# A change to a kernel

A Trainium2 kernel in raw Bass. Each change is traced through the code before it is run; then its result is given, and at the end why.

## The inputs

From the reference program:

~~~python
D_MODEL = 1024
BATCH = 1
SEQ = 512
DEPTH = 2
N_EVEN = (DEPTH + 1) // 2
N_ODD = DEPTH // 2
RMS_EPS = 1e-6
D_FF = 2816
MAX_POS_OFFSET = 1024
GLA_HEADS = 4
GLA_DK = 128
GLA_DV = 256
GLA_QK = GLA_HEADS * GLA_DK
GLA_V = GLA_HEADS * GLA_DV
GLA_GATE_RANK = 16
GLA_GATE_NORMALIZER = 16.0
GLA_CHUNK = 64
SSM_HEADS = 16
SSM_HEADDIM = 64
SSM_DINNER = SSM_HEADS * SSM_HEADDIM
SSM_GROUPS = 4
SSM_DSTATE = 128
SSM_CONV = 4
SSM_CHUNK = 64
SSM_CONV_DIM = SSM_DINNER + 2 * SSM_GROUPS * SSM_DSTATE
AB_SPLITS = (GLA_QK, GLA_QK, GLA_V, GLA_V, GLA_GATE_RANK, SSM_DINNER, SSM_CONV_DIM, SSM_HEADS)
AB_IN = sum(AB_SPLITS)
AB_CAT = GLA_V + SSM_DINNER
MLA_HEADS = 8
MLA_Q_RANK = 384
MLA_KV_RANK = 256
MLA_NOPE = 128
MLA_ROPE = 64
MLA_V = 128
MLA_QK = MLA_NOPE + MLA_ROPE
MLA_DOWN = MLA_Q_RANK + MLA_KV_RANK + MLA_ROPE
ROPE_THETA = 10000.0
ATTN_BLOCK = 128
kernel_name = "hybrid_gla_ssd_mla_macaron"
~~~

The reference program's inputs, by name, type and shape:

~~~text
x: float32 [1, 512, 1024]
positions: int32 [1, 512]
ffn1_pre_norm: float32 [2, 1024]
ffn1_w_gate: float32 [2, 1024, 2816]
ffn1_w_up: float32 [2, 1024, 2816]
ffn1_w_down: float32 [2, 2816, 1024]
ffn1_post_norm: float32 [2, 1024]
mix_pre_norm: float32 [2, 1024]
mix_post_norm: float32 [2, 1024]
ffn2_pre_norm: float32 [2, 1024]
ffn2_w_gate: float32 [2, 1024, 2816]
ffn2_w_up: float32 [2, 1024, 2816]
ffn2_w_down: float32 [2, 2816, 1024]
ffn2_post_norm: float32 [2, 1024]
ab_w_in: float32 [1, 1024, 6176]
gla_w_gate2: float32 [1, 16, 512]
gla_b_gate2: float32 [1, 512]
gla_norm: float32 [1, 256]
ssm_conv_w: float32 [1, 4, 2048]
ssm_conv_b: float32 [1, 2048]
ssm_dt_bias: float32 [1, 16]
ssm_a_log: float32 [1, 16]
ssm_d: float32 [1, 16]
ssm_norm: float32 [1, 1024]
ab_w_out: float32 [1, 2048, 1024]
mla_w_down: float32 [1, 1024, 704]
mla_q_norm: float32 [1, 384]
mla_w_uq: float32 [1, 384, 1536]
mla_kv_norm: float32 [1, 256]
mla_w_ukv: float32 [1, 256, 2048]
mla_w_o: float32 [1, 1024, 1024]
~~~

## The kernel

This version passes the check below. Parts that the changes do not touch are left out, as marked.

~~~python
from contextlib import ExitStack
import numpy as np
import concourse.bass as bass
from concourse import mybir
F32 = mybir.dt.float32
F32R = mybir.dt.float32r
I32 = mybir.dt.int32
U8 = mybir.dt.uint8
ALU = mybir.AluOpType
ACT = mybir.ActivationFunctionType
AX_X = mybir.AxisListType.X
ds = bass.ds
P = 128
T = 512
NC = T // P
D = 1024
DK = D // P
F = 2816
FT = F // P
EPS = 1e-6
N_FFN = 4
N_SUB = 6
EVEN, ODD = 1, 4
GH, GDV = 4, 256
RANK = 16
SPANS = (64, 32, 16, 8, 4, 2, 1)
SH, SV, SG = 16, 64, 4
# ... lines 28 to 34 stand in the diff
FIRST = ("gate_up0", "qk_small", "gate_up1", "gate_up2", "latent", "gate_up3")
LAST = ("down0", "even_out", "down1", "down2", "odd_out", "down3")
SCORE_SCALE = (P + ROPE) ** -0.5
PAIRS = FT // 2
GROUPS = (PAIRS + 1) // 2
HALF_T = T // 2
def plan_down():
    order = []
    for m in range(GROUPS):
        order += [(name, m) for name in (("M1", "M6", "M5") if m == GROUPS - 1 else ("M6", "M5", "M1"))]
    for m in range(GROUPS - 2):
        order += [("M7", m), ("M3", m)]
    order += [(name, m) for name in ("M7", "M3") for m in (GROUPS - 2, GROUPS - 1)]
    return order + [("M4", m) for m in range(GROUPS)] + [("M2", m) for m in range(GROUPS)]
DOWN = plan_down()
DOWN_AT = {item: n for n, item in enumerate(DOWN)}
WEIGHT_ROW = {"M1": 0, "M3": 2, "M2": 3}
SUM_ROW = {"M5": 0, "M7": 1, "M6": 2, "M4": 3}
UNIT = {"M1": 0, "M5": 1, "M6": 2, "M4": 0, "M2": 1, "M7": 2, "M3": 3}
BANK = {"M1": 6, "M2": 6, "M6": 2, "M7": 2, "M4": 2, "M5": 4, "M3": 4}
PHASE_A = 3 * GROUPS
# ... lines 56 to 65 stand in the diff
TURN = (TURN_1, TURN_2, 2 * np.pi - TURN_1 - TURN_2)
PI_BELOW = float(np.nextafter(np.float32(np.pi), np.float32(0)))
def plan_stages():
    ffn = [[(f"gate_up{f}", 2 * FT), (f"down{f}", len(DOWN))] for f in range(N_FFN)]
    groups = [stage for g in range(SG) for stage in ((f"xbc{g}", 4), (f"z{g}", 2))]
    even = [("qk_small", 2 * GH + 1), ("vg", 16)] + groups + [("even_out", 16)]
    odd = [("latent", 6), ("up", 9), ("odd_out", 8)]
    stages, first = {}, 0
    for name, slots in ffn[0] + even + ffn[1] + ffn[2] + odd + ffn[3]:
        stages[name] = (first, slots)
        first += slots
    return stages, first
def plan_ring(stages, total):
    inner = set()
    for name in ["qk_small", "vg", "latent", "up"] + [name for g in range(SG) for name in (f"xbc{g}", f"z{g}")]:
        inner |= set(range(stages[name][0], sum(stages[name])))
    for name, count in (("even_out", 6), ("odd_out", 4)):
        inner |= set(range(stages[name][0], stages[name][0] + count))
    user, buffer, before = [None] * RING, [], []
# ... lines 85 to 95 left out
    at = {}
# ... lines 97 to 126 left out
def build_trunk(nc, dram, sums, spilled, out):
    stages, total_slots = plan_stages()
    buffer_of, slot_before = plan_ring(stages, total_slots)
    norms = plan_norms()
    first_slot = [stages[name][0] for name in FIRST] + [total_slots]
    last_slot = [stages[name][0] for name in LAST]
    half_slots = [stages[name][1] // 2 for name in LAST]
    tail_slot = [last_slot[s] + 2 * half_slots[s] - TAIL for s in range(N_SUB)]
    with ExitStack() as ctx:
        def sb(name, shape, dt=F32):
            return ctx.enter_context(nc.sbuf_tensor(name, shape, dt))
        def sem(name):
            return ctx.enter_context(nc.semaphore(name))
# ... lines 140 to 142 left out
        ident = sb("ident", [P, P])
        ones = sb("ones", [P, P])
        stats = sb("stats", [P, 8, N_SUB + 1, NC])
        x = sb("x", [P, NC, D])
        raw = [sb(f"raw{r}", [P, D]) for r in range(RAW)]
        w_hi = [sb(f"w_hi{r}", [P, D], F32R) for r in range(INNER)]
        w_lo = [sb(f"w_lo{r}", [P, D], F32R) for r in range(INNER)]
        temps, = parts(("temps", 8, T, F32))
        for r in range(INNER, RING):
            w_hi.append(sb(f"w_hi{r}", [P, D], F32R))
            w_lo.append(sb(f"w_lo{r}", [P, D], F32R))
        scaled = [temps[:, b, :] for b in range(2)]
        other = [temps[:, 2 + b, :] for b in range(2)]
        square_sum = temps[:, 4, :]
        diag = other[1].rearrange("p (c t) -> p c t", c=NC)
        late_rows, = parts(("late_rows", 2, T, F32))
        gain_pre = sb("gain_pre", [P, D])
        early_rows, = parts(("early_rows", 2, T, F32))
        gain_post = sb("gain_post", [P, D])
        SSF0, SSF1, MEANF, RF, SSX0, SSX1, MEANX, RX = range(8)
        def stat(what, b, c):
            return stats[:, what, b, c:c + 1]
        AROWS = 2 * FT
        normed, update = parts(("normed", DK, T, F32), ("update", DK, T, F32))
        h_hi = sb("h_hi", [P, DK, T], F32R)
        h_lo = sb("h_lo", [P, DK, T], F32R)
        cat, = parts(("cat", AROWS, T, F32R))
        o_lo, _, o_hi = parts(("o_lo", MH, T, F32R), ("before_o_hi", 4, T, F32), ("o_hi", MH, T, F32R))
# ... lines 171 to 177 stand in the diff
        rstd_col = sb("rstd_col", [P, NC])
        minus_half = sb("minus_half", [P, NC])
        conv_w = mixer_cols[:, 0:64].rearrange("p (i k) -> p i k", k=4)
        conv_b = mixer_cols[:, 64:80]
        gla_bias = mixer_cols[:, 80:84]
        gla_gain = mixer_cols[:, 84:86]
        ssm_gain = mixer_cols[:, 94:102]
        dt_bias = mixer_cols[0:DT_ROWS, 102:103]
        a_log = mixer_cols[0:DT_ROWS, 103:104]
        head_one = mixer_cols[0:DT_ROWS, 110:126]
        head_cum = mixer_cols[0:DT_ROWS, 126:142]
        source_scale, source_bias = mixer_cols[0:DT_ROWS, 142:143], mixer_cols[0:DT_ROWS, 143:144]
        latent_gain = mixer_cols[:, 104:109]
        inv_freq = mixer_cols[:, 109:110]
        def rows(region, at, count=1):
            return region[:, at:at + count, :].rearrange("p r t -> p (r t)")
        def squares_before(b, what, c):
            if b == 0:
                return 2 * c + 2
            order = ["F0", "X0", "F1", "X1", "F2", "X2", "F3", "X3"]
            at = order[:order.index(f"{what}{c}") + 1]
            if b == N_SUB:
                return 8 + 16 * (b - 1) + NC + c + 1
            return 8 + 16 * (b - 1) + NC + sum(2 if name[0] == "X" else 1 for name in at)
        chunks_before = [sum(1 if r in FFN_OF else NC - 1 for r in range(s)) for s in range(N_SUB)]
# ... lines 203 to 212 stand in the diff
        def four(row):
            return row.rearrange("p (k t) -> p k t", k=4)
        V_ROWS, G_ROWS, Q, K, LOG_A, SMALL = 0, 8, 16, 20, 24, 28
        CAT_HEAD, CAT_GROUP = (30, 34, 0, 8), (4, 12, None, 20)
        Z_ROWS = (28, 29, 42, 43)
        cat_hi_row = [CAT_HEAD[h] + m for h in range(GH) for m in range(2)]
        cat_lo_row = [CAT_HEAD[h] + 2 + m for h in range(GH) for m in range(2)]
        for g in range(SG):
            cat_hi_row += list(Z_ROWS[:2]) if g == 2 else [CAT_GROUP[g], CAT_GROUP[g] + 1]
            cat_lo_row += list(Z_ROWS[2:]) if g == 2 else [CAT_GROUP[g] + 2, CAT_GROUP[g] + 3]
        small, dt_rows, far1, far2, exp_cum = [rows(a_rows, n)[0:DT_ROWS, :] for n in (SMALL, 29, 43, 38, 39)]
        cum_early = rows(a_rows, 42)[0:DT_ROWS, :]
        gate2 = rows(a_rows, 32)
        HALF_P = P // 2
        MASKS = len(SPANS) * HALF_P + P
        masks_in = rows(a_rows, 34, 2)[:, 0:MASKS]
# ... lines 229 to 292 left out
        gain_pre_in, gain_post_in = sem("gain_pre_in"), sem("gain_post_in")
        x_in = [sem(f"x_in{c}") for c in range(NC)]
        consts_made, gain_row_in, gain_spread = sem("consts_made"), sem("gain_row_in"), sem("gain_spread")
        raw_in = [sem(f"raw_in{r}") for r in range(RAW)]
        hi_done, lo_done = sem("hi_done"), sem("lo_done")
        slot_done, chunk_done = sem("slot_done"), sem("chunk_done")
        square_done = sem("square_done")
        update0_done, update1_done = sem("update0_done"), sem("update1_done")
        meanf_ready, rf_ready = sem("meanf_ready"), sem("rf_ready")
        x_ready = sem("x_ready")
        meanx_ready, rx_ready = sem("meanx_ready"), sem("rx_ready")
        normed_ready, turned = sem("normed_ready"), sem("turned")
        h_hi_ready, h_lo_ready = sem("h_hi_ready"), sem("h_lo_ready")
        sums_ready, mean_ready, rstd_col_ready = sem("sums_ready"), sem("mean_ready"), sem("rstd_col_ready")
        diag_ready, spread_ready, rstd_ready = sem("diag_ready"), sem("spread_ready"), sem("rstd_ready")
        silu_done = sem("silu_done")
# ... lines 309 to 315 stand in the diff
        e1_done, v_done, u2_done = sem("e1_done"), sem("v_done"), sem("u2_done")
        c22_done, u3_done, c12_done = sem("c22_done"), sem("u3_done"), sem("c12_done")
        c21_done, c11_done = sem("c21_done"), sem("c11_done")
        def uses(f, j, ring):
            return f * len(range(j % ring, PAIRS, ring)) + j // ring
        dve_step, act_step, stored = sem("dve_step"), sem("act_step"), sem("stored")
        tile_taken, small_taken, vg_taken, z_taken = sem("tile_taken"), sem("small_taken"), sem("vg_taken"), sem("z_taken")
        tokens_done = sem("tokens_done")
        conv_started, conv_step, conv_done = sem("conv_started"), sem("conv_step"), sem("conv_done")
        x_silu, bc_silu = sem("x_silu"), sem("bc_silu")
        decay_logits, logit_ready, softplus_ready = sem("decay_logits"), sem("logit_ready"), sem("softplus_ready")
        log_a_ready = sem("log_a_ready")
        gla_diff, gla_decay, gla_factors = sem("gla_diff"), sem("gla_decay"), sem("gla_factors")
        gla_products, gla_merged, states_ready = sem("gla_products"), sem("gla_merged"), sem("states_ready")
        keys_turned, keys_taken = sem("keys_turned"), sem("keys_taken")
        gla_out, head_squares, head_gated, head_turned = sem("gla_out"), sem("head_squares"), sem("head_gated"), sem("head_turned")
# ... lines 332 to 353 left out
        up_first = stages["up"][0]
        tile_signals, tiles_inside = [], 0
        for kind, _, m, at, _ in odd_tiles:
            end = at + {"k": KR, "q": QR, "v": KR * NC}[kind] - 1
            if end == up_end[end // 8] and (kind != "v" or m == NC - 1):
                tile_signals.append((slot_done, up_first + end // 8 + 1))
# ... lines 360 to 364 left out
        stream = stages["vg"][0]
        DECAY_BANKS = (4, 5, 5, 4)
        INNER_END = last_slot[EVEN] + 6
        @block.sync
        def _(sp):
            def load(n, src):
                if n >= RAW:
                    sp.wait_ge(lo_done, n - RAW + 1)
                sp.dma_start(raw[n % RAW][:, :], src[:, :]).then_inc(raw_in[n % RAW], 16)
            def load_pair(n, f, name, m):
                if name in SUM_ROW:
                    for j in range(2 * m, min(2 * m + 2, PAIRS)):
                        sp.wait_ge(job_out[j % 2], 16 * (uses(f, j, 2) + 1))
                source, row = (sums[f], SUM_ROW[name]) if name in SUM_ROW else (dram[f"w_down{f}"], WEIGHT_ROW[name])
                count = min(2, PAIRS - 2 * m)
# ... lines 380 to 402 stand in the diff
                sp.wait_ge(normed_ready, 8 * s)
                if s == EVEN + 1:
                    sp.wait_ge(group_turned, 2 * SG)
                sp.dma_start(gain_pre[:, :], dram["gains"][s:s + 1, :].to_broadcast([P, D])).then_inc(gain_pre_in, 16)
            def load_gain_post(s):
                if s:
                    sp.wait_ge(update1_done, NC * s)
                if s == EVEN:
                    sp.wait_ge(group_turned, 2 * SG)
                sp.dma_start(gain_post[:, :], dram["gains"][N_SUB + s:N_SUB + s + 1, :].to_broadcast([P, D])).then_inc(gain_post_in, 16)
            load_x(0)
            load_x(1)
            load(0, dram["w_gate_up0"][0])
            load(1, dram["w_gate_up0"][1])
            load_x(2)
            load(2, dram["w_gate_up0"][2])
            load_x(3)
            for s in range(N_SUB):
                names = [n for n in stages if first_slot[s] <= stages[n][0] < first_slot[s + 1]]
                for name in names:
                    first, slots = stages[name]
                    for n in range(RAW if first == 0 else 0, slots):
                        if name.startswith("down"):
# ... lines 426 to 442 stand in the diff
                            load_gain_post(s)
            for c in range(NC):
                for half in range(2):
                    sp.wait_ge(x_ready, 8 * (N_SUB - 1) + 2 * c + half + 1)
                    sp.dma_start(out[c * P:c * P + P, half * T:half * T + T], x[:, c, half * T:half * T + T]).then_inc(stored, 16)
            sp.wait_ge(stored, 16 * 2 * NC)
        @block.gpsimd
        def _(pool):
            nc.gpsimd.memset(ones[:, :], 1.0).then_inc(consts_made, 1)
            nc.gpsimd.memset(minus_half[:, :], -0.5).then_inc(consts_made, 1)
            pool.wait_ge(consts_made, 2)
            def split_low(n):
                pool.wait_ge(lo_done, n)
                pool.wait_ge(hi_done, n + 1)
                nc.gpsimd.tensor_tensor(w_lo[buffer_of[n]][:, :], raw[n % RAW][:, :],
                                        w_hi[buffer_of[n]][:, :].bitcast(F32), ALU.subtract).then_inc(lo_done, 1)
            def split_some(name, start, stop):
                for n in range(start, stop):
                    split_low(stages[name][0] + n)
# ... lines 462 to 483 left out
                    split_some("up", 1, 5)
                    power(norms["q_latent"], rstd_q)
                    split_some("up", 5, 9)
                    split_some("odd_out", 0, INNER)
        @block.scalar
        def _(act):
            steps = [0]
            def after(ins):
                steps[0] += 1
                ins.then_inc(act_step, 1)
                act.wait_ge(act_step, steps[0])
            def copy(to, source, scale=1.0):
                return nc.scalar.activation(to, source, ACT.Copy, scale=scale)
            def split_high(n):
                act.wait_ge(raw_in[n % RAW], 16 * (n // RAW + 1))
# ... lines 499 to 504 stand in the diff
                squares[0] += 1
                if n >= 2:
                    act.wait_ge(square_done, n - 1)
                to_junk = four(junk[n % 2][:, :]) if len(source.shape) == 3 else junk[n % 2][:, :]
                nc.scalar.activation(to_junk, source, ACT.Square, scale=1.0 / 32.0, accum_out=to).then_inc(square_done, 1)
            def square0(b, c):
                if b - 1 in FFN_OF:
                    f = FFN_OF[b - 1]
                    act.wait_ge(c22_done if c < 2 else c12_done, 2 * f + c % 2 + 1)
                    mean_square(chunk(update, c, 1), stat(SSF0, b, c))
                    return
                act.wait_ge(slot_done, last_slot[b - 1] + half_slots[b - 1])
                mean_square(ps[:, c, :], stat(SSF0, b, c))
            def wait_chunk(b, c):
                if c < NC - 1:
                    act.wait_ge(chunk_done, chunks_before[b - 1] + c + 1)
                else:
                    act.wait_ge(slot_done, first_slot[b])
            def square1(b, c):
                if b - 1 in FFN_OF:
                    act.wait_ge(c21_done if c < 2 else c11_done, 2 * FFN_OF[b - 1] + c % 2 + 1)
# ... lines 526 to 540 left out
            def boundary(b):
                first = first_slot[b]
# ... lines 543 to 563 left out
                if b - 1 in FFN_OF:
# ... lines 565 to 567 left out
                if b - 1 in FFN_OF:
# ... lines 569 to 575 left out
                if b == ODD:
                    act.dma_start(angle[0].bitcast(I32), dram["positions"].to_broadcast([P, T])).then_inc(odd_in, 16)
                    act.dma_start(causal, dram["causal"]).then_inc(odd_in, 16)
                    act.dma_start(turn_mat, dram["turn"]).then_inc(odd_in, 16)
# ... lines 580 to 587 left out
            def out_stage(s, n, done=0):
                for j in range(done, max(2 * half_slots[s] - TAIL, half_slots[s] + 1)):
                    stop = min(last_slot[s] + j + 1 + RING, first_slot[s + 1] + 2, total_slots)
                    while n < stop and (slot_before[n] is None or slot_before[n] <= last_slot[s] + j):
                        split_high(n)
                        n += 1
                    if j == half_slots[s]:
                        for c in range(NC):
                            square0(s + 1, c)
                assert n == min(first_slot[s + 1] + 2, total_slots), (s, n, first_slot[s + 1])
            def ffn(f, s):
                first = first_slot[s]
                for tile in range(FT):
                    j, odd_tile = divmod(tile, 2)
                    act.wait_ge(slot_done, first + 2 * tile + 1)
                    if tile >= 2:
                        act.wait_ge(a_ready, FT * f + tile - 1)
                    nc.scalar.activation(silu_rows[odd_tile], ps[:, (4 + 2 * tile) % 8, :], ACT.Silu).then_inc(silu_done, 1)
                    split_high(first + 2 * tile + RING)
                    split_high(first + 2 * tile + 1 + RING)
# ... lines 608 to 616 stand in the diff
                        for c in range(2):
                            copy(chunk(update, 2 + c, 0), four(ps[:, BANK["M1"] + c, :])).then_inc(e1_done, 1)
                    stop = min(at + k + 1 + RING, total_slots)
                    while n < stop and slot_before[n] <= at + k:
                        split_high(n)
                        n += 1
                    for j in range(PAIRS):
                        if k == REFINED_AFTER[j]:
                            act.wait_ge(back_in[j % 4], 16 * (uses(f, j, 4) + 1))
# ... lines 626 to 631 stand in the diff
                    if k == C12_AFTER + 2:
                        square0(s + 1, 2)
                        square0(s + 1, 3)
                assert n == min(first_slot[s + 1], total_slots), (s, n, first_slot[s + 1])
            def even():
                first = first_slot[EVEN]
                upcoming = {"slot": first + 4, "block": 0, "tile": 0, "z": 0, "x": 0, "bc": 0}
                def take(n):
                    act.wait_ge(slot_done, first + n + 1)
                    h, is_query = (n - 1) // 2, n % 2 == 1
                    copy(rows(a_rows, (Q if is_query else K) + h), ps[:, qk_bank(n), :],
                         float(P) ** -0.5 if is_query else 1.0).then_inc(tile_taken, 1)
                def split_to(place):
                    while upcoming["slot"] < min(stream + place // 8 + 4, INNER_END):
                        split_high(upcoming["slot"])
                        upcoming["slot"] += 1
                def wait_tokens(block, c, slots):
                    if c < NC - 1:
                        act.wait_ge(tokens_done, 3 * block + c + 1)
                    else:
                        act.wait_ge(slot_done, slots)
                def take_blocks(place):
                    while upcoming["block"] < 4 and 32 * (upcoming["block"] + 1) <= place:
# ... lines 655 to 662 left out
                def take_z(place):
                    while upcoming["z"] < SG and gates_end[upcoming["z"]] <= place:
                        g = upcoming["z"]
                        for half in range(2):
                            if half:
                                act.wait_ge(slot_done, stream + gates_end[g] // 8)
# ... lines 669 to 672 left out
                def conv_to(place):
                    while upcoming["tile"] < 16 and tile_end[upcoming["tile"]] <= place:
                        n = upcoming["tile"]
                        of = conv_column(n)
                        act.wait_ge(slot_done, stream + tile_end[n] // 8)
# ... lines 678 to 694 left out
                def clear(place):
                    take_blocks(place)
                    conv_to(place)
                    take_z(place)
                def keep_up(place):
                    clear(place)
                    for g in range(SG):
                        if tile_end[4 * g + 1] + 3 <= place:
                            silu_x(g)
                        if tile_end[4 * g + 3] + 3 <= place:
                            silu_bc(g)
                    split_to(place)
# ... lines 707 to 837 left out
            def odd():
                first = first_slot[ODD]
                def take_latent(n):
                    act.wait_ge(slot_done, first + n + 1)
# ... lines 842 to 930 left out
            act.dma_start(gain_row, dram["gains"][0:1, :]).then_inc(gain_row_in, 16)
            act.dma_start(ident[:, :], dram["ident"]).then_inc(consts_in, 16)
            for s in range(N_SUB):
                boundary(s)
                if s == 0:
                    act.dma_start(mixer_cols[:, 0:144], dram["mixer_cols"]).then_inc(cols_in, 16)
                if s == EVEN:
                    act.wait_ge(cols_in, 16)
                    act.wait_ge(update1_done, NC)
                    act.dma_start(masks_in, dram["level_mask"]).then_inc(even_in, 16)
                    act.dma_start(tri, dram["tri"]).then_inc(even_in, 16)
                    act.dma_start(gate2[A_LOW:A_LOW_AGAIN + RANK, :], dram["gate2"]).then_inc(even_in, 16)
                    even()
                elif s == ODD:
                    odd()
                else:
                    ffn(FFN_OF[s], s)
            boundary(N_SUB)
        @block.tensor
        def _(pe):
# ... lines 951 to 990 left out
            def first_four(s):
                first = first_slot[s]
# ... lines 993 to 1004 left out
                for half in range(2):
                    pe.wait_ge(h_lo_ready, 8 * s + 4 * half + 4)
                    for m in range(2 if (s, half) == (0, 0) else 0, 4):
# ... lines 1008 to 1016 left out
                        if half:
                            last.then_inc(slot_done, 1)
                        elif s and m == 0:
                            turn_chunk(s, 2)
                        elif m == 2:
                            turn_chunk(s, 3)
            def first_half(s, source, source_ready):
                for j in range(half_slots[s]):
                    n = last_slot[s] + j
                    slot_ready(n)
                    for part in range(2):
                        k = 2 * j + part
                        source_ready(k)
                        for c in range(NC):
# ... lines 1031 to 1036 left out
                            if part == 1 and c == NC - 1:
                                last.then_inc(slot_done, 1)
                            yield
            def second_half(s, source):
                first, slots = last_slot[s], half_slots[s]
                for j in range(slots - TAIL):
# ... lines 1043 to 1049 left out
                    last.then_inc(slot_done, 1)
                for c in range(NC):
                    for j in range(slots - TAIL, slots):
# ... lines 1053 to 1059 left out
                        if c == NC - 1:
                            last.then_inc(slot_done, 1)
# ... lines 1062 to 1067 left out
            def down_product(f, n, name, part, j, c):
                hi_at = UNIT[name] * HALF_T + c * P
                lo_at = hi_at + (3 if name in ("M1", "M5", "M6") else 4) * HALF_T
                return token_products(BANK[name] + c, n, part, pair(j)[:, hi_at:hi_at + P], pair(j)[:, lo_at:lo_at + P], j == 0, j == PAIRS - 1)
            def bank_free(f, name, c):
                if c == 0 and name in ("M6", "M5", "M1"):
                    pe.wait_ge(a_ready, FT * f + {"M6": FT - 2, "M5": FT - 1, "M1": FT}[name])
# ... lines 1075 to 1083 left out
            def down(f, s):
                at = last_slot[s]
                tail = DOWN_AT["M2", GROUPS - TAIL]
                for k, (name, m) in enumerate(DOWN[:tail]):
                    slot_ready(at + k)
                    for part in range(min(2, PAIRS - 2 * m)):
                        j = 2 * m + part
                        if name in ("M6", "M5", "M1"):
                            pe.wait_ge(first_lo, PAIRS * f + j + 1)
                        else:
                            pe.wait_ge(second_lo, PAIRS * f + j + 1)
# ... lines 1095 to 1098 left out
                    last.then_inc(slot_done, 1)
                for c in range(2):
                    for k in range(tail, len(DOWN)):
# ... lines 1102 to 1104 left out
                        for part in range(min(2, PAIRS - 2 * m)):
                            last = down_product(f, at + k, name, part, 2 * m + part, c)
                        if c:
                            last.then_inc(slot_done, 1)
# ... lines 1109 to 1114 left out
            def ffn(f, s):
                first = first_slot[s]
                first_four(s)
                for n in range(4, 2 * FT):
                    if n >= 8:
                        pe.wait_ge(a_ready, FT * f + (n - 8) // 2 + 1)
# ... lines 1121 to 1123 left out
                    last.then_inc(slot_done, 1)
                down(f, s)
            def even():
# ... lines 1127 to 1132 left out
                def tile(n, bank):
                    slot_ready(n)
                    for block in range(DK):
                        last = products(bank, n, block * P, h_hi[:, block, :], h_lo[:, block, :], block == 0, block == DK - 1)
                        if block == DK - 1:
                            last.then_inc(slot_done, 1)
                        yield
                def token_tiles(first, free):
                    for n in range(4):
                        slot_ready(first + n)
                        for c in range(NC):
                            for part in range(2):
# ... lines 1145 to 1148 left out
                                if c == NC - 1 and part == 1:
                                    last.then_inc(slot_done, 1)
                                elif block == DK - 1:
                                    last.then_inc(tokens_done, 1)
                                yield
                def gates(g):
                    first = stream + gates_end[g] // 8 - 2
                    for n in range(2):
                        slot_ready(first + n)
                        b = buffer_of[first + n]
                        for c in range(NC):
# ... lines 1160 to 1162 left out
                            for part in range(4):
# ... lines 1164 to 1167 left out
                                if c == NC - 1 and part == 3:
                                    last.then_inc(slot_done, 1)
                                elif block == DK - 1:
# ... lines 1171 to 1173 left out
                def projections():
                    for n in range(4, 9):
                        if n == 8:
                            pe.wait_ge(tile_taken, QK0 + 4)
                        yield from tile(first_slot[s] + n, qk_bank(n))
# ... lines 1179 to 1181 left out
                    for g in range(SG):
                        for m in range(4):
# ... lines 1184 to 1186 left out
                            elif m < 2:
# ... lines 1188 to 1194 left out
                def project_to(place):
                    while placed[0] < place:
# ... lines 1197 to 1359 left out
            def odd():
                s = ODD
                first = first_slot[ODD]
                free = {4: (latent_lo_ready, 1), 5: (latent_lo_ready, 2), 6: (krope_taken, 1), 7: (latent_lo_ready, 3),
                        0: (latent_lo_ready, 4), 1: (latent_square, QR + KR)}
                def latent(n):
# ... lines 1366 to 1368 left out
                    last.then_inc(slot_done, 1)
# ... lines 1370 to 1385 left out
                def tile(u):
# ... lines 1387 to 1390 left out
                    for n in range(blocks):
# ... lines 1392 to 1402 left out
                        if kind != "v" and n < blocks - 1 and at == up_end[at // 8]:
                            last.then_inc(slot_done, 1)
# ... lines 1405 to 1433 left out
                def turned_block(n, bank, at, kc, queries):
                    for place, qt in enumerate(queries):
                        source = probs[n % 2][:, PROBS_AT[qt] + kc * P:PROBS_AT[qt] + kc * P + P]
                        last = nc.tensor.transpose(ps[:, bank, at + place * P:at + place * P + P], source, ident[:, :])
# ... lines 1438 to 1504 left out
            for s in range(N_SUB):
                if s == EVEN:
                    even()
                elif s == ODD:
                    odd()
                else:
                    ffn(FFN_OF[s], s)
        @block.vector
        def _(dve):
# ... lines 1514 to 1528 left out
            def split_low(n):
                dve.wait_ge(hi_done, n + 1)
                tt(w_lo[buffer_of[n]][:, :], raw[n % RAW][:, :], w_hi[buffer_of[n]][:, :].bitcast(F32),
                   ALU.subtract).then_inc(lo_done, 1)
            def update0(b, c):
                dve.wait_ge(square_done, 8 + 16 * (b - 1) + c + 1)
                dve.wait_ge(gain_post_in, 16 * b)
                if b - 1 in FFN_OF:
# ... lines 1537 to 1540 left out
            def update1(b, c):
                dve.wait_ge(square_done, squares_before(b, "F", c))
                ts(stat(MEANF, b, c), stat(SSF0, b, c), stat(SSF1, b, c), EPS, ALU.add, ALU.add).then_inc(meanf_ready, 1)
                if b - 1 in FFN_OF:
# ... lines 1545 to 1548 left out
            def add_c11(b, c):
                if c < NC - 1:
                    dve.wait_ge(chunk_done, chunks_before[b - 1] + 1)
                else:
                    dve.wait_ge(slot_done, first_slot[b])
# ... lines 1554 to 1579 left out
            def boundary(b):
                first = first_slot[b]
# ... lines 1582 to 1618 left out
                if b - 1 in FFN_OF:
# ... lines 1620 to 1624 left out
                if b - 1 in FFN_OF:
# ... lines 1626 to 1654 left out
                    split_low(first + 4)
                    split_low(first + 5)
            def out_stage(s, n, done=0):
                if s == ODD:
                    dve.wait_ge(lo_done, n)
                for j in range(done, max(2 * half_slots[s] - TAIL, half_slots[s] + 1)):
                    stop = min(last_slot[s] + j + 1 + RING, first_slot[s + 1] + 2, total_slots)
                    while n < stop and (slot_before[n] is None or slot_before[n] <= last_slot[s] + j):
                        split_low(n)
                        n += 1
                    if j == half_slots[s]:
                        for c in range(NC):
                            update0(s + 1, c)
            def ffn(f, s):
                first = first_slot[s]
                for tile in range(FT):
# ... lines 1671 to 1687 stand in the diff
                    if odd_tile:
                        settle()
                        stt(s2, s1, -1.0, a11, ALU.mult, ALU.subtract).then_inc(first_sums, 1)
                        dve.wait_ge(first_sums, PAIRS * f + j + 1)
                        stt(s4, a12, -1.0, s2, ALU.mult, ALU.subtract).then_inc(second_sums, 1)
# ... lines 1693 to 1701 stand in the diff
                dve.wait_ge(job_in[j % 2], 16 * (uses(f, j, 2) + 1))
                signal(tt(b11, b11, b12, ALU.add))
                after(tt(b12, b12, b22, ALU.add))
                after(tt(b22, b11, b22, ALU.add))
                tt(b21, b22, b21, ALU.add).then_inc(weight_sums, 1)
            def down_stage(f, s, n):
                at = last_slot[s]
                def add_bank(to, source, name, c, done):
                    tt(to, source, four(ps[:, BANK[name] + c, :]), ALU.add).then_inc(done, 1)
                for k in range(C21_AFTER + 1):
                    if k == U2_AFTER:
                        dve.wait_ge(slot_done, at + U2_AFTER + 1)
                        for c in range(2):
                            dve.wait_ge(e1_done, 2 * f + c + 1)
                            add_bank(chunk(update, c, 0), chunk(update, 2 + c, 0), "M6", c, u2_done)
                    if k == V_AFTER:
                        dve.wait_ge(slot_done, at + V_AFTER + 1)
# ... lines 1719 to 1721 left out
                    if k == C22_AFTER:
                        dve.wait_ge(slot_done, at + C22_AFTER + 1)
                        for c in range(2):
                            dve.wait_ge(v_done, 2 * f + c + 1)
                            add_bank(chunk(update, c, 1), chunk(update, 2 + c, 1), "M7", c, c22_done)
                            add_bank(chunk(update, c, 0), chunk(update, c, 0), "M7", c, u3_done)
                    if k == C12_AFTER:
                        dve.wait_ge(slot_done, at + C12_AFTER + 1)
                        for c in range(2):
                            dve.wait_ge(c22_done, 2 * f + c + 1)
                            add_bank(chunk(update, 2 + c, 1), chunk(update, 2 + c, 1), "M3", c, c12_done)
                    if k == C21_AFTER:
                        dve.wait_ge(slot_done, at + C21_AFTER + 1)
                        for c in range(2):
                            dve.wait_ge(u3_done, 2 * f + c + 1)
                            add_bank(chunk(update, c, 0), chunk(update, c, 0), "M4", c, c21_done)
                    stop = min(at + k + 1 + RING, total_slots)
                    while n < stop and slot_before[n] <= at + k:
                        split_low(n)
# ... lines 1741 to 1748 stand in the diff
                               ALU.subtract).then_inc(second_lo, 1)
                    if C12_AFTER < k <= C12_AFTER + NC:
                        update0(s + 1, k - C12_AFTER - 1)
            def even():
                first = first_slot[EVEN]
                upcoming = {"slot": first + 4, "tile": 0}
                def split_to(place):
                    while upcoming["slot"] < min(stream + place // 8 + 4, INNER_END):
                        split_low(upcoming["slot"])
                        upcoming["slot"] += 1
                def conv_to(place):
                    while upcoming["tile"] < 16 and tile_end[upcoming["tile"]] <= place:
                        n = upcoming["tile"]
                        of, row = conv_column(n), rows(a_rows, conv_row(n))
                        dve.wait_ge(conv_started, n + 1)
                        for back in (1, 2, 3):
                            if back > 1:
                                dve.wait_ge(conv_step, 2 * n + back - 1)
                            stt(row[:, back:T], ps[:, conv_bank(n), 0:T - back], conv_w[:, of, 3 - back:4 - back], row[:, back:T],
                                ALU.mult, ALU.add).then_inc(conv_step if back < 3 else conv_done, 1)
                        upcoming["tile"] += 1
                def keep_up(place):
                    conv_to(place)
                    split_to(place)
# ... lines 1773 to 1814 left out
                def head(h):
# ... lines 1816 to 1903 left out
                    elif h == 1:
# ... lines 1905 to 1981 left out
                dve.wait_ge(slot_done, first + 1)
# ... lines 1983 to 2116 left out
            for s in range(N_SUB):
# ... lines 2118 to 2121 left out
                elif s == ODD:
                    odd()
                else:
                    ffn(FFN_OF[s], s)
# ... lines 2126 to 2150 left out
def lay_out(a):
# ... lines 2152 to 2156 left out
    for f in range(N_FFN):
        ffn, layer = ("ffn1", "ffn2")[f % 2], f // 2
        gate, up = blocks_of(a[ffn + "_w_gate"][layer]), blocks_of(a[ffn + "_w_up"][layer])
        arrays[f"w_gate_up{f}"] = np.stack([gate, up], axis=1).reshape(2 * FT, P, D)
        down = a[ffn + "_w_down"][layer].reshape(PAIRS, 2, P, 2, T)
        arrays[f"w_down{f}"] = np.stack([down[:, 0, :, 0], down[:, 0, :, 1], down[:, 1, :, 1], down[:, 1, :, 0]], axis=2)
# ... lines 2163 to 2182 left out
    down = a["mla_w_down"][0]
    kv_at, rope_at = QR * P, (QR + KR) * P
    arrays["w_latent"] = blocks_of(np.concatenate([down[:, kv_at:rope_at], down[:, rope_at:], down[:, rope_at:], down[:, :kv_at]], axis=1))
# ... lines 2186 to 2188 left out
    for kind, i, m, block, _ in plan_odd()[0]:
        if kind == "k":
            up[block:block + KR] = ukv[:, 2 * i + m, :P].reshape(KR, P, P)
        elif kind == "q":
            w = np.concatenate([uq[:, 2 * i, P:], uq[:, 2 * i + 1, P:]], axis=1) if m == 0 else uq[:, 2 * i + m - 1, :P]
            up[block:block + QR] = w.reshape(QR, P, P)
        elif m == 0:
# ... lines 2196 to 2218 left out
def kernel(**inputs):
# ... lines 2220 to 2223 left out
    dram = {k: nc.dram_tensor("in_" + k, v.shape, mybir.dt.from_np(v.dtype), kind="ExternalInput").ap() for k, v in arrays.items()}
    out = nc.dram_tensor("out_x", (T, D), F32, kind="ExternalOutput").ap()
    sums = [nc.dram_tensor(f"sums{f}", (PAIRS, P, 4, T), F32, kind="Internal").ap() for f in range(N_FFN)]
    spilled = [nc.dram_tensor(f"spilled{f}", (PAIRS, P, 2 * T), F32, kind="Internal").ap() for f in range(N_FFN)]
    build_trunk(nc, dram, sums, spilled, out)
    result = run_bass_kernel_spmd(nc, [{"in_" + k: v for k, v in arrays.items()}], core_ids=[0])
    return result.results[0]["out_x"][None]
~~~

## The check

Each version is built for the chip and then run in the instruction-level simulator with its race detector on. The run must end, and the outputs must be finite and agree with the reference within bounds. A version can fail by a data race, a semaphore race, a deadlock, NaN or inf, wrong values, a read of memory that it has not written, or a refusal by the build. The simulator fills memory that was never written with NaN and refuses most reads of bytes that still belong to an earlier tile. The race detector takes semaphore waits and drains, with what follows from them, as order. Queue order serves between TensorE's matmuls and transposes, except in the row-tile case below; on another engine it does not order a compute instruction's write after an earlier compute instruction's read, whatever the distance. It also counts as data races, when nothing orders them, two engines on one PSUM bank and 32-partition quadrant, reads included; two matmuls from different row tiles of one tiling mode into one bank and quadrant; and two Pool instructions in which different Q7 cores both read or both write the same 16 partitions, the cores being counted from each operand's start partition. A wait on an engine's compute instruction covers its earlier compute instructions. Most reads of SBUF or PSUM bytes last written under another tensor's name are refused, padding included.

## Change 1, to the kernel above

~~~diff
--- before.py
+++ after.py
@@ -28,7 +28,7 @@
 A_LOW, A_LOW_AGAIN, DT_ROWS = 64, 96, 64
 AHEAD = 7
 MH, QR, KR, ROPE = 8, 3, 2, 64
-RAW = 3
+RAW = 4
 RING, INNER = 6, 4
 TAIL = 4
 FFN_OF = {0: 0, 2: 1, 3: 2, 5: 3}
@@ -56,10 +56,8 @@
 E1_AFTER, V_AFTER, U2_AFTER = [DOWN_AT[name, GROUPS - 1] for name in ("M1", "M5", "M6")]
 C22_AFTER, C12_AFTER, C21_AFTER = [DOWN_AT[name, GROUPS - 1] for name in ("M7", "M3", "M4")]
 REFINED_AFTER = [3 * (j // 2) + 3 + j % 2 for j in range(PAIRS)]
-JOB_LOAD = [min(4 * j + 11, 49) for j in range(PAIRS)]
-JOB_STORE = [min(4 * j + 16, 53) for j in range(PAIRS)]
-SPILL = [4 * j + 13 for j in range(PAIRS)]
-RELOAD = [2 * FT + 9 if j < 4 else 2 * FT + 14 + 3 * ((j - 4) // 2) + j % 2 for j in range(PAIRS)]
+JOB_PAIRS = (6, 2)
+RELOAD_AFTER = [j // 2 for j in range(4)] + [REFINED_AFTER[j] + 1 for j in range(PAIRS - 4)]
 ROUND = 1.5 * 2 ** 23
 TURN_1 = 6.28125
 TURN_2 = float(np.float32(round((2 * np.pi - TURN_1) * 2 ** 20) / 2 ** 20))
@@ -171,7 +169,7 @@
         _, latent_hi, latent_lo = parts(("before_latent", 32, T, F32), ("latent_hi", 5, T, F32R), ("latent_lo", 5, T, F32R))
         a_rows, = parts(("a_rows", AROWS, T, F32))
         a_split = sb("a_split", [P, AROWS, T], F32R)
-        extra = sb("extra", [P, 6, T])
+        extra = sb("extra", [P, 4, T])
         junk = [sb(f"junk{n}", [P, T], U8) for n in range(2)]
         mixer_cols = sb("mixer_cols", [P, 172])
         mean = sb("mean", [P, NC])
@@ -203,10 +201,9 @@
         def pair(j):
             return rows(a_split, 4 * j, 4)
         spare_rows = a_rows.rearrange("p (j r) t -> p j r t", r=4)
-        job_rows = [spare_rows[:, 4 * b:4 * b + 4, 3, :] for b in range(2)]
-        silu_rows = [rows(a_rows, 4 * (8 + b) + 3) for b in range(2)]
-        first_raw = rows(extra, 0, 2)
-        second_raw = [rows(extra, 2 + 2 * p, 2) for p in range(2)]
+        silu_rows = [rows(a_rows, 4 * b + 3) for b in range(2)]
+        job_rows = [spare_rows[:, JOB_PAIRS[b]:JOB_PAIRS[b] + 4, 3, :] for b in range(2)]
+        first_raw, second_raw = rows(extra, 0, 2), rows(extra, 2, 2)
         back = [rows(normed, 2 * q, 2) for q in range(4)]
         def chunk(tensor, c, half):
             return tensor[:, 4 * half:4 * half + 4, c * P:c * P + P]
@@ -309,7 +306,7 @@
         a_ready = sem("a_ready")
         first_sums, second_sums = sem("first_sums"), sem("second_sums")
         first_hi, first_lo, second_hi, second_lo = sem("first_hi"), sem("first_lo"), sem("second_hi"), sem("second_lo")
-        spill_out = [sem(f"spill_out{p}") for p in range(2)]
+        spill_out = sem("spill_out")
         back_in = [sem(f"back_in{q}") for q in range(4)]
         job_in, job_out = [sem(f"job_in{b}") for b in range(2)], [sem(f"job_out{b}") for b in range(2)]
         weight_sums = sem("weight_sums")
@@ -380,23 +377,6 @@
                 sp.wait_ge(lo_done, n - RAW + 1)
                 sp.dma_start(raw[n % RAW][:, 0:count * T].rearrange("p (j t) -> p j t", t=T),
                              source[2 * m:2 * m + count, :, row, :].rearrange("j p t -> p j t")).then_inc(raw_in[n % RAW], 16)
-            def load_job(f, j):
-                if uses(f, j, 2):
-                    sp.wait_ge(job_out[j % 2], 16 * uses(f, j, 2))
-                sp.dma_start(job_rows[j % 2], dram[f"w_down{f}"][j]).then_inc(job_in[j % 2], 16)
-            def store_job(f, j):
-                sp.wait_ge(weight_sums, PAIRS * f + j + 1)
-                sp.dma_start(sums[f][j], job_rows[j % 2]).then_inc(job_out[j % 2], 16)
-            def spill(f, j):
-                sp.wait_ge(second_sums, PAIRS * f + j + 1)
-                sp.dma_start(spilled[f][j], second_raw[j % 2]).then_inc(spill_out[j % 2], 16)
-            def reload(f, j):
-                sp.wait_ge(spill_out[j % 2], 16 * (uses(f, j, 2) + 1))
-                if j < 4:
-                    sp.wait_ge(slot_done, stages[f"down{f}"][0])
-                else:
-                    sp.wait_ge(second_lo, PAIRS * f + j - 3)
-                sp.dma_start(back[j % 4], spilled[f][j]).then_inc(back_in[j % 4], 16)
             def load_x(c):
                 sp.dma_start(x[:, c, :], dram["x"][c * P:c * P + P, :]).then_inc(x_in[c], 16)
             def load_gain_pre(s):
@@ -426,17 +406,6 @@
                             load_pair(first + n, FFN_OF[s], *DOWN[n])
                         else:
                             load(first + n, dram["w_" + name][n])
-                        if s in FFN_OF:
-                            place = first + n - first_slot[s]
-                            for j in range(PAIRS):
-                                if place == JOB_STORE[j]:
-                                    store_job(FFN_OF[s], j)
-                                if place == SPILL[j]:
-                                    spill(FFN_OF[s], j)
-                                if place == JOB_LOAD[j]:
-                                    load_job(FFN_OF[s], j)
-                                if place == RELOAD[j]:
-                                    reload(FFN_OF[s], j)
                         if first + n == (last_slot[s] + 11 if s == EVEN else first_slot[s] + 8) and s + 1 < N_SUB:
                             load_gain_pre(s + 1)
                         if first + n == {EVEN: last_slot[s] + 11, ODD: last_slot[s]}.get(s, first_slot[s] + 7):
@@ -499,6 +468,21 @@
                 if slot_before[n] is not None:
                     act.wait_ge(slot_done, slot_before[n] + 1)
                 copy(w_hi[buffer_of[n]][:, :], raw[n % RAW][:, :]).then_inc(hi_done, 1)
+            def load_job(f, j):
+                if uses(f, j, 2):
+                    act.wait_ge(job_out[j % 2], 16 * uses(f, j, 2))
+                act.dma_start(job_rows[j % 2], dram[f"w_down{f}"][j]).then_inc(job_in[j % 2], 16)
+            def store_job(f, j):
+                act.wait_ge(weight_sums, PAIRS * f + j + 1)
+                act.dma_start(sums[f][j], job_rows[j % 2]).then_inc(job_out[j % 2], 16)
+            def spill(f, j):
+                act.wait_ge(second_sums, PAIRS * f + j + 1)
+                act.dma_start(spilled[f][j], second_raw).then_inc(spill_out, 16)
+            def reload(f, j):
+                act.wait_ge(spill_out, 16 * (PAIRS * f + j + 1))
+                if j >= 4:
+                    act.wait_ge(second_lo, PAIRS * f + j - 3)
+                act.dma_start(back[j % 4], spilled[f][j]).then_inc(back_in[j % 4], 16)
             squares = [0]
             def mean_square(source, to):
                 n = squares[0]
@@ -608,9 +592,21 @@
                     if odd_tile:
                         act.wait_ge(first_sums, PAIRS * f + j + 1)
                         copy(pair(j)[:, 0:3 * HALF_T], first_raw[:, HALF_T:4 * HALF_T]).then_inc(first_hi, 1)
+                        if j:
+                            store_job(f, j)
+                        if j + 1 < PAIRS:
+                            load_job(f, j + 1)
+                    elif j == 0:
+                        load_job(f, 0)
+                    else:
+                        spill(f, j - 1)
+                        if j == 1:
+                            store_job(f, 0)
+                spill(f, PAIRS - 1)
                 down_stage(f, s, last_slot[s] + RING)
             def down_stage(f, s, n):
                 at = last_slot[s]
+                act.wait_ge(slot_done, at)
                 for k in range(C21_AFTER + 1):
                     if k == E1_AFTER:
                         act.wait_ge(slot_done, at + E1_AFTER + 1)
@@ -626,6 +622,9 @@
                             act.wait_ge(first_lo, PAIRS * f + PAIRS)
                             act.wait_ge(slot_done, at + 3 * (j // 2) + 3)
                             copy(pair(j)[:, 0:4 * HALF_T], back[j % 4]).then_inc(second_hi, 1)
+                    for j in range(PAIRS):
+                        if k == RELOAD_AFTER[j]:
+                            reload(f, j)
                     if k == C12_AFTER + 1:
                         square0(s + 1, 0)
                         square0(s + 1, 1)
@@ -1671,17 +1670,17 @@
                     j, odd_tile = divmod(tile, 2)
                     dve.wait_ge(silu_done, FT * f + tile + 1)
                     dve.wait_ge(slot_done, first + 2 * tile + 2)
-                    raw_pair = second_raw[j % 2] if odd_tile else first_raw
+                    raw_pair = second_raw if odd_tile else first_raw
                     if not odd_tile and PAIRS * f + j:
                         dve.wait_ge(first_lo, PAIRS * f + j)
-                    if odd_tile and uses(f, j, 2):
-                        dve.wait_ge(spill_out[j % 2], 16 * uses(f, j, 2))
+                    if odd_tile and PAIRS * f + j:
+                        dve.wait_ge(spill_out, 16 * (PAIRS * f + j))
                     tt(raw_pair[:, 0:2 * HALF_T], silu_rows[odd_tile], ps[:, (5 + 2 * tile) % 8, :], ALU.mult).then_inc(a_ready, 1)
                     split_low(first + 2 * tile + RING)
                     if odd_tile:
                         dve.wait_ge(a_ready, FT * f + tile + 1)
                         a21, a11, s1, s2 = [first_raw[:, n * HALF_T:(n + 1) * HALF_T] for n in range(4)]
-                        a22, a12, s3, s4 = [second_raw[j % 2][:, n * HALF_T:(n + 1) * HALF_T] for n in range(4)]
+                        a22, a12, s3, s4 = [second_raw[:, n * HALF_T:(n + 1) * HALF_T] for n in range(4)]
                         signal(tt(s1, a22, a21, ALU.subtract))
                         signal(tt(s3, a11, a21, ALU.subtract))
                     split_low(first + 2 * tile + 1 + RING)
@@ -1693,9 +1692,10 @@
                         dve.wait_ge(first_hi, PAIRS * f + j + 1)
                         tt(pair(j)[:, 3 * HALF_T:6 * HALF_T], first_raw[:, HALF_T:4 * HALF_T], pair(j)[:, 0:3 * HALF_T].bitcast(F32),
                            ALU.subtract).then_inc(first_lo, 1)
+                        if j == 0:
+                            sum_weights(f, 0)
                     elif tile:
-                        sum_weights(f, j - 1)
-                sum_weights(f, PAIRS - 1)
+                        sum_weights(f, j)
                 down_stage(f, s, last_slot[s] + RING)
             def sum_weights(f, j):
                 b11, b12, b22, b21 = [job_rows[j % 2][:, n, :] for n in range(4)]
@@ -1741,8 +1741,8 @@
                         n += 1
                     for j in range(PAIRS):
                         if k == REFINED_AFTER[j]:
-                            if j == 0:
-                                for b in range(2):
+                            for b in range(2):
+                                if j == JOB_PAIRS[b]:
                                     dve.wait_ge(job_out[b], 16 * len(range(b, PAIRS, 2)) * (f + 1))
                             dve.wait_ge(second_hi, PAIRS * f + j + 1)
                             tt(pair(j)[:, 4 * HALF_T:8 * HALF_T], back[j % 4], pair(j)[:, 0:4 * HALF_T].bitcast(F32),
~~~

### Trace

1. The diff, hunk by hunk.
 - `RAW` goes 3 to 4: the `raw` buffers, the `raw_in` semaphores, every `n % RAW`, the lead in `load` and `load_pair`, and the loop start in the sync block.
 - The `JOB_LOAD`, `JOB_STORE`, `SPILL` and `RELOAD` tables are replaced by `JOB_PAIRS` and `RELOAD_AFTER`.
 - `extra` goes from 6 to 4 rows.
 - `silu_rows`, `job_rows`, `first_raw` and `second_raw` are re-indexed; `second_raw` becomes a single buffer.
 - `spill_out` becomes one semaphore.
 - The sync block loses its four job/spill helpers and the calls to them.
 - The scalar block gains these helpers, with calls in `ffn` and `down_stage`, and a `slot_done` wait.
 - The vector block follows: `second_raw`, the `spill_out` counts, the time of `sum_weights`, and the `job_out` waits.

2. Space. One more `raw` is 1024 × 4 = 4096 bytes per partition. `extra` loses 2 × 512 × 4 = 4096 bytes. The net growth is 0. `rows(extra, 2, 2)` ends at row 4, inside the new shape. Uses of `extra` in left-out lines cannot be judged.

3. `RAW` = 4 in the preload. Does each of the first slots still have a load? The sync block prints, without a gap, `load_x(0)`, `load_x(1)`, `load(0, ...)`, `load(1, ...)`, `load_x(2)`, `load(2, ...)`, `load_x(3)`. So slots 0, 1 and 2 are loaded by hand. The loop follows: `for n in range(RAW if first == 0 else 0, slots)`. For `gate_up0`, `first` is 0 and `slots` is 2 × 22 = 44.
 - Before: range(3, 44), which starts with slot 3 exactly after the three hand loads.
 - After: range(4, 44). Slot 3 belongs neither to the hand loads nor to the loop. `load_x(3)` fills `x`, not `raw`, and increments `x_in[3]`.

4. Who increments `raw_in[3]`? Only slots with n % 4 = 3 do: 3, 7, 11 and so on. Slot 3 is not issued, so the first increment comes from `load(7, ...)`. That call first executes `sp.wait_ge(lo_done, n - RAW + 1)`, that is `lo_done` ≥ 4.

5. Who waits on it? `split_high(3)` runs `act.wait_ge(raw_in[n % RAW], 16 * (n // RAW + 1))`, that is `raw_in[3]` ≥ 16. The vector `split_low(3)` waits `hi_done` ≥ 4, and only then takes `lo_done` to 4. By hand:
 - loads 0 to 2 land; the splits of slots 0 to 2 bring `hi_done` and `lo_done` to 3;
 - `load(4)` waits `lo_done` ≥ 1, `load(5)` ≥ 2, `load(6)` ≥ 3, and all three go out;
 - `load(7)` waits `lo_done` ≥ 4, which needs `hi_done` = 4, which needs `split_high(3)`, which needs `raw_in[3]` ≥ 16, which needs `load(7)`.
 This is a closed cycle among the sync, scalar and vector queues. Could another engine bring `lo_done` to 4? The Pool `split_low` waits on `lo_done` ≥ n and `hi_done` ≥ n + 1 as well, so slot 3 stays blocked on either engine. Could a left-out line load slot 3? In the code before the change the loop itself loaded slot 3, so no other load of it belongs there, and `raw_in[3]` did not exist. The cycle holds.

6. The moved job DMAs. `load_job(f, j + 1)` is issued at tile 2j + 1, and `sum_weights(f, j)` runs on the vector engine at tile 2j (pair 0 at tile 1).
 - f = 0, j = 0: `load_job(0, 0)` at tile 0; the sum runs at tile 1; `store_job(0, 0)` at tile 2 waits `weight_sums` ≥ 1.
 - j = 2: its load at tile 3 waits `job_out[0]` ≥ 16, from the store issued at tile 2.
 - j = 10: sum at tile 20, store at tile 21, which waits `weight_sums` ≥ 11.
 The order of issue on the scalar queue closes no second cycle.

7. The single `second_raw`. Is it overwritten before its spill has read it? The vector engine waits `spill_out` ≥ 16 × (11f + j) at odd tiles, and `spill(f, j - 1)` is issued at tile 2j, one tile earlier on the scalar queue. For f = 0, j = 1 the value is 16, met by spill 0. Each spill waits `second_sums`. For the last pair, `spill(f, 10)` follows tile 21. `reload(f, j)` waits the full count 16 × (11f + j + 1). Could a later spill's increments stand in for an earlier one's? Spill j + 1 waits for `second_sums` of pair j + 1, behind the vector wait on spill j, so two are never in flight on `spill_out`. The Trainium skill's DMA page warns of two DMAs sharing one semaphore; the vector wait keeps them apart here.

8. Job rows against refined rows. `JOB_PAIRS` gives rows 27, 31, 35, 39 and 11, 15, 19, 23; the silu rows are 3 and 7. They are disjoint. The refined write covers `4 * HALF_T` to `8 * HALF_T`, rows 4j + 2 and 4j + 3, so row 3 of pair j is overwritten in turn. The vector wait on `job_out[1]` comes at j = 2 and on `job_out[0]` at j = 6, each before the first job row it guards; `REFINED_AFTER` rises with j, so later pairs are covered too.

9. Reloads. `RELOAD_AFTER` is 0, 0, 1, 1, then `REFINED_AFTER[j] + 1`. For j = 4 this is 4: `reload` waits `second_lo` ≥ 1, which the vector engine gives after k = 3 for pair 0. Pairs 0 to 3 are covered by `act.wait_ge(slot_done, at)`. The wait for pair 4's `back_in[0]` comes at `REFINED_AFTER[4]` = 9, after its reload. This closes.

10. Weighing. The rearranged spill and job traffic is ordered by the lines in steps 6 to 9. Step 5 is met at the fourth weight block of the first feed-forward stage, on every schedule, before any of that traffic runs. Nothing printed gives an earlier race or a build refusal. The forecast is a hang: slot 3 has no load, `split_high(3)` waits for ever, and `load(7)` waits behind it.

Verdict before the run: it deadlocks (chance of passing: 3 in 100).

### Result

The version deadlocked.

~~~text
DeadlockException: Deadlock detected!
simulate(): machine quiescent with 66 timeline(s) still parked — deadlock:
  core 0 I-1145: parked on SemWait { wait: SyncWait { sync_type: semaphore, id: 124, ant_name: Some("meanf_ready"), wait_mode: sem_ge_imm, wait_value: Some(1), wait_reg: None }, receive_overhead_ns: 35 }
  core 0 I-1334: parked on SemWait { wait: SyncWait { sync_type: semaphore, id: 116, ant_name: Some("raw_in3"), wait_mode: sem_ge_imm, wait_value: Some(16), wait_reg: None }, receive_overhead_ns: 8 }
[cut]
~~~

## Trying a fix

Steps 3 to 5 found this fault: the parked wait on `raw_in3` for 16 is `split_high(3)`, and the one on `meanf_ready` for 1 stands downstream; the rest is cut. The repair must load slot 3 before `load(4, ...)`; a fourth hand load keeps `range(RAW ...)` and hand loads equal.

~~~diff
--- before.py
+++ after.py
@@ -398,4 +398,5 @@
             load(2, dram["w_gate_up0"][2])
             load_x(3)
+            load(3, dram["w_gate_up0"][3])
             for s in range(N_SUB):
                 names = [n for n in stages if first_slot[s] <= stages[n][0] < first_slot[s + 1]]
~~~

`load(3, ...)` has n below `RAW`, so it waits for nothing; `raw_in[3]` reaches 16, slot 3 is split, and `load(7)` gets its `lo_done` of 4. Its place on the sync queue is the one it had before the change, and no space is added. The risk left is a second fault in the moved spill and job traffic, which the hang cut off; its counts in steps 6 to 9 close on a second reading. Chance of passing: 88 in 100.

The patched version passed the check.

The run confirms that the missing load alone held the version up, and that the moved spill, job and reload traffic passes the check; the patched version was not run on a chip. The patch cures the fault and gives up nothing of the change. "before `load(4, ...)`" is too strict: `load(7, ...)` is the first load that waits for slot 3, so any place ahead of it would do. The call of `split_high(3)` stands in left-out lines; the parked wait on `raw_in3` for 16 fits slot 3 and no other slot. Starting the loop at slot 3 would serve too.

## Why change 1 failed

The deciding rule comes from the code: a wait needs an increment that does not itself depend on that wait. With `RAW = 3` the loop began at slot 3 and issued that load, which protected the kernel before the change. A chip would be harmed too: the Trainium skill's hang guide lists unsatisfiable semaphore waits as a cause of kernel hangs.

The trace in hindsight. The forecast of a hang was right, and steps 3 to 5 decided it. Step 8 treats `pair(j)`, a view of `a_split`, and `job_rows`, a view of `a_rows`, as sharing bytes; the definition of `parts`, which places `a_rows`, is left out, but the vector waits on `job_out` before the refined write fit that reading. Step 1 lists `first_raw` among the re-indexed rows, but it stays `rows(extra, 0, 2)`. In step 9 the entry for pair j from 4 on is `REFINED_AFTER[j - 4] + 1`; the value 4 given there for pair 4 is right. Step 2 leaves the left-out uses of `extra` unjudged. The patched version keeps the moved spill, job and reload traffic and passes, which agrees with steps 6 to 9 as far as the check goes.

To carry over. When the depth of a load ring changes, list which slots the hand-written preload issues and where the loop starts, and check that every slot has exactly one load.
